# A change to a kernel

A Trainium2 kernel in raw Bass. Each change is traced through the code before it is run; then its result is given, and at the end why.

## The inputs

From the reference program:

~~~python
D_MODEL = 2048
BATCH = 1
SEQ = 256
DEPTH = 1
MIX_WIDTH = D_MODEL
POOL_WIDTH = MIX_WIDTH // 2
POOL_WINDOWS = (2, 4, 8, 16)
POOL_GROUP = POOL_WIDTH // len(POOL_WINDOWS)
FOX_WIDTH = MIX_WIDTH - POOL_WIDTH
FOX_HEADS = 8
FOX_HEAD_DIM = FOX_WIDTH // FOX_HEADS
Q_BLOCK = 128
IN_COLS = POOL_WIDTH + 3 * FOX_WIDTH + FOX_HEADS
N_MEM = 256
XATTN_HEADS = 4
XATTN_HEAD_DIM = D_MODEL // XATTN_HEADS
PEER_HEADS = 8
PEER_KEYS = 128
PEER_EXPERTS = PEER_KEYS * PEER_KEYS
PEER_QUERY_DIM = 256
PEER_HALF = PEER_QUERY_DIM // 2
PEER_TOPK = 16
PEER_TOKEN_CHUNK = 128
EPS = 1e-6
kernel_name = "hymba_pool_fox_peer_layer"
_drawn_inputs = setup_inputs
def setup_inputs(seed: int = 0) -> dict:
    key = jax.random.key(seed)
    ks = jax.random.split(key, 24)
    n = jax.random.normal
    D = D_MODEL
    f32 = jnp.float32
    return {
        "x": n(ks[0], (BATCH, SEQ, D), f32),
        "mem": n(ks[1], (BATCH, N_MEM, D), f32),
        "mix_norm": 1.0 + 0.05 * n(ks[2], (DEPTH, D), f32),
        "w_in": n(ks[3], (DEPTH, D, IN_COLS), f32) * D ** -0.5,
        "b_forget": 3.0 + 0.1 * n(ks[4], (DEPTH, FOX_HEADS), f32),
        "pool_w": n(ks[5], (DEPTH, len(POOL_WINDOWS), POOL_GROUP, POOL_GROUP), f32) * POOL_GROUP ** -0.5,
        "pool_scale": 1.0 + 0.1 * n(ks[6], (DEPTH, POOL_WIDTH), f32),
        "w_out": n(ks[7], (DEPTH, MIX_WIDTH, D), f32) * MIX_WIDTH ** -0.5,
        "xattn_norm": 1.0 + 0.05 * n(ks[8], (DEPTH, D), f32),
        "mem_norm": 1.0 + 0.05 * n(ks[9], (DEPTH, D), f32),
        "xattn_wq": n(ks[10], (DEPTH, D, D), f32) * D ** -0.5,
        "xattn_wk": n(ks[11], (DEPTH, D, D), f32) * D ** -0.5,
        "xattn_wv": n(ks[12], (DEPTH, D, D), f32) * D ** -0.5,
        "xattn_wo": n(ks[13], (DEPTH, D, D), f32) * D ** -0.5,
        "peer_norm": 1.0 + 0.05 * n(ks[14], (DEPTH, D), f32),
        "peer_wq": n(ks[15], (DEPTH, D, PEER_HEADS * PEER_QUERY_DIM), f32) * D ** -0.5,
        "peer_sub_keys": n(ks[16], (DEPTH, PEER_HEADS, 2, PEER_KEYS, PEER_HALF), f32) * PEER_HALF ** -0.5,
        "peer_u": n(ks[17], (DEPTH, PEER_EXPERTS, D), f32) * D ** -0.5,
        "peer_v": n(ks[18], (DEPTH, PEER_EXPERTS, D), f32) * 0.3,
        "final_norm": 1.0 + 0.05 * n(ks[19], (D,), f32),
    }
def setup_inputs(seed=0):
    import zlib
    import numpy as np
    out = dict(_drawn_inputs(seed))
    spreads = {}
    factors = {'b_forget': 24.424, 'xattn_norm': 5.683, 'mem_norm': 4.429, 'peer_norm': 6.705}
    for name, (base, spread) in spreads.items():
        noise = np.random.default_rng([zlib.crc32(name.encode()), seed]).standard_normal(out[name].shape)
        drawn = base * np.exp(spread * noise) if base else spread * noise
        out[name] = __import__('jax').numpy.asarray(drawn.astype(out[name].dtype))
    for name, factor in factors.items():
        out[name] = (out[name] * factor).astype(out[name].dtype)
    return out
~~~

## The kernel

This version passes the check below. Parts that the changes do not touch are left out, as marked.

~~~python
import concourse.bass as bass
from concourse import mybir
from contextlib import ExitStack
class Steps:
    def __init__(self, engine, semaphore, passed=None):
        self.engine, self.semaphore, self.passed, self.n = engine, semaphore, passed, 0
    def __call__(self, instruction, apart=False):
        instruction.then_inc(self.semaphore, 1)
        self.n, self.steps = self.n + 1, self.steps + 1
        self.engine.wait_ge(self.semaphore, self.n)
        if apart:
            self.engine.sem_inc(self.passed, 1)
# ... lines 13 to 23 left out
):
    F32, F32R, BF16, U32 = mybir.dt.float32, mybir.dt.float32r, mybir.dt.bfloat16, mybir.dt.uint32
    ALU, ACT, AX = mybir.AluOpType, mybir.ActivationFunctionType, mybir.AxisListType
    P = 128
    S, D = x.shape[1], x.shape[2]
    TT = S // P
    KT = D // P
    PW = pool_scale.shape[1]
    FH = b_forget.shape[1]
    FD = (D - PW) // FH
    WINDOWS = (2, 4, 8, 16)
    GT = PW // len(WINDOWS) // P
# ... lines 36 to 38 left out
    PH = peer_sub_keys.shape[1]
    KEYS = peer_sub_keys.shape[3]
    TOP = 16
    EPS = 1e-6
    LOW, MASKED = -3.0e38, -1.0e30
    assert TT == 2 and FD == P and XT == 4 and KEYS == P and S == mem.shape[1]
    CW, KC = 512, 2
    CH = KT // KC
    RING = 4
    HALF = CH // 2
    CT = CW // P
    assert HALF == RING
    ITEMS = {}
    at = 0
    for name, cols in (("in", PW + 3 * (D - PW)), ("k", D), ("v", D), ("out", D), ("q", D), ("o", D), ("peer", D)):
        ITEMS[name] = (at, cols // CW)
        at += cols // CW
    LAST = at - 1
    T_IN = (PW + 2 * (D - PW)) // CW
    GROUPS = TT * PH
# ... lines 59 to 61 left out
    KB = 1024
# ... lines 63 to 75 left out
    t2_hi, t2_lo = put("t2_hi", [P, KT, S], F32R, at_t2), put("t2_lo", [P, KT, S], F32R, at_t2 + 16 * KB)
    raw = put("raw", [P, RING, KC, CW], F32, at_raw)
    w_hi = put("w_hi", [P, RING, KC, CW], F32R, at_split)
    w_lo = put("w_lo", [P, RING, KC, CW], F32R, at_split + 16 * KB)
# ... lines 80 to 92 left out
    hn = put("hn", [P, TT, D], F32, at_k)
    foxT = put("foxT", [P, PW // P + 2 * FH, S], F32, at_v)
    memv = put("memv", [P, TT, D], F32, at_v)
    peer_gain = put("peer_gain", [P, D], F32, at_v)
    scores = put("scores", [P, TT, PH * 2 * KEYS], F32, at_v)
# ... lines 98 to 104 left out
    hs = put("hs", [P, 2, TT, CW], F32, at_f)
# ... lines 106 to 109 left out
    pq = put("pq", [P, 2, CT, S], F32, at_f)
# ... lines 111 to 123 left out
    G_MIX, G_MEM, G_X, G_PEER, G_POOL = 0, KT, 2 * KT, 3 * KT, 4 * KT
# ... lines 125 to 129 left out
    rstd = put("rstd", [P, TT], F32)
# ... lines 131 to 159 left out
    dots = put("dots", [P, 2, TOP], F32)
    acts = put("acts", [P, 2, TOP], F32)
# ... lines 162 to 165 left out
    w_q_r, w_o_r, w_peer_r = rows(xattn_wq), rows(xattn_wo), rows(peer_wq)
    u_rows, v_rows = peer_u.rearrange("o n d -> (o n) d"), peer_v.rearrange("o n d -> (o n) d")
    with ExitStack() as ctx:
        acc = ctx.enter_context(nc.psum_tensor("acc", [P, 2, 2, CW], F32))
        misc = ctx.enter_context(nc.psum_tensor("misc", [P, 4, CW], F32))
        def sem(name):
            return ctx.enter_context(nc.semaphore(name))
        mem_landed, small_landed, pool_landed = sem("mem_landed"), sem("small_landed"), sem("pool_landed")
        sk_landed, pgain_landed, fgain_landed, out_landed = sem("sk_landed"), sem("pgain_landed"), sem("fgain_landed"), sem("out_landed")
# ... lines 175 to 181 stand in the diff
        tr_ready, tr_hi, tr_lo = sem("tr_ready"), sem("tr_hi"), sem("tr_lo")
        f_done, fa_ready, fl_ready, cum_ready = sem("f_done"), sem("fa_ready"), sem("fl_ready"), sem("cum_ready")
        diff_ready, poolT_done = sem("diff_ready"), sem("poolT_done")
        qk_done, qk_read, fneg_ready, fexp_done, fp_ready = sem("qk_done"), sem("qk_read"), sem("fneg_ready"), sem("fexp_done"), sem("fp_ready")
        pT_done, pT_copied, fo_done, fo_hi, fo_lo = sem("pT_done"), sem("pT_copied"), sem("fo_done"), sem("fo_hi"), sem("fo_lo")
        h_copied = sem("h_copied")
        xs_done, xneg_ready, xexp_done, xp_ready = sem("xs_done"), sem("xneg_ready"), sem("xexp_done"), sem("xp_ready")
        xpT_done, xpT_copied, xo_done, xo_hi, xo_lo = sem("xpT_done"), sem("xpT_copied"), sem("xo_done"), sem("xo_hi"), sem("xo_lo")
        skT_done, skT_copied, ps_done, scores_ready = sem("skT_done"), sem("skT_copied"), sem("ps_done"), sem("scores_ready")
        u_landed = [sem(f"u_landed{s}") for s in range(4)]
        v_landed = [sem(f"v_landed{s}") for s in range(4)]
        routed, idx_v_ready, nbest_ready, gexp_done = sem("routed"), sem("idx_v_ready"), sem("nbest_ready"), sem("gexp_done")
        dot_done, gelu_done, wts_ready, diag_ready, v_used = sem("dot_done"), sem("gelu_done"), sem("wts_ready"), sem("diag_ready"), sem("v_used")
        y_gained, y_rstd = sem("y_gained"), sem("y_rstd")
        y_done, y_added, y_squared, y_var, y_root, y_ready = sem("y_done"), sem("y_added"), sem("y_squared"), sem("y_var"), sem("y_root"), sem("y_ready")
        dve_step, act_step, pool_step, passed = sem("dve_step"), sem("act_step"), sem("pool_step"), sem("passed")
        x_squared, table_ready, zero_ready, v_added, y_scaled = sem("x_squared"), sem("table_ready"), sem("zero_ready"), sem("v_added"), sem("y_scaled")
        block = ctx.enter_context(nc.Block())
# ... lines 200 to 205 stand in the diff
        PAIR0 = {"x": 0, "mem": PAIRS, "h1": 2 * PAIRS, "h2": 3 * PAIRS}
        BY_DVE = [k for k in range(TOP) if k % 3 == 2]
        BY_PE = [k for k in range(TOP) if k % 3 != 2]
        E0 = ITEMS["peer"][0]
# ... lines 210 to 212 left out
        def _(sp):
# ... lines 214 to 237 left out
            n0, items = ITEMS["o"]
            item(n0, w_o_r, 0, chunks=range(HALF))
            sp.wait_ge(xpT_done, XH)
            sp.dma_start(skraw[:, :, :], peer_sub_keys[0].rearrange("h c k d -> k (h c) d")).then_inc(sk_landed, 16)
            item(n0, w_o_r, 0, chunks=range(HALF, CH))
            sp.wait_ge(xo_done, 2 * XH)
            sp.dma_start(peer_gain[:, :], peer_norm[0:1, :].to_broadcast([P, D])).then_inc(pgain_landed, 16)
# ... lines 245 to 253 stand in the diff
                    sp.wait_ge((y_scaled, y_ready)[half], c + 1)
                    cols = slice(half * D // 2, (half + 1) * D // 2)
                    sp.dma_start(out[0, c * P:(c + 1) * P, cols], y_out[:, c, cols]).then_inc(out_landed, 16)
            sp.wait_ge(out_landed, 16 * 2 * TT)
        @block.gpsimd
        def _(pool):
# ... lines 260 to 263 left out
            def low_parts(n, half):
                for j in range(half * HALF, half * HALF + HALF, 2):
                    pool.wait_ge(hi_done, n * CH + (j + 1))
                    nc.gpsimd.tensor_tensor(w_lo[:, j % RING, :, :], raw[:, j % RING, :, :],
                                            w_hi[:, j % RING, :, :].bitcast(F32), ALU.subtract).then_inc(lo_even, 1)
# ... lines 269 to 287 left out
            def gather_u(p, q, k, fresh=False):
                if not (fresh and k < 4):
                    wait_apart(pool, dot_done, p * TOP + (k - 3))
                nc.gpsimd.indirect_dma_start(
                    out=u_ring[:, k % 4, :], out_offset=None, in_=u_rows,
                    in_offset=bass.IndirectOffsetOnAxis(ap=idx_u[:, q, k:k + 1], axis=0)).then_inc(u_landed[k % 4], 16)
            def gather_v(g, q, k, fresh=False):
                if not (fresh and k < 4):
                    wait_apart(pool, v_used, g * TOP + (k - 3))
# ... lines 297 to 308 stand in the diff
            pool.wait_ge(routed, 1)
            for part, ks in EARLY:
                if part is not None:
# ... lines 312 to 319 stand in the diff
            pool.wait_ge(idx_v_ready, GROUPS)
            for k in range(TOP):
                if k - 4 in BY_DVE:
                    pool.wait_ge(v_added, BY_DVE.index(k - 4) + 1)
                elif k >= 4:
                    pool.wait_ge(v_used, (GROUPS - 1) * TOP + BY_PE.index(k - 4) + 1)
                else:
                    pool.wait_ge(v_used, (GROUPS - 1) * TOP + k - 3)
# ... lines 328 to 331 left out
        def _(act):
            def high_parts(n, half, first=False, chunks=None):
                for j in chunks or range(half * HALF, half * HALF + HALF):
                    act.wait_ge(raw_landed[j % RING], n * (2 * 16) + 16 * (j // RING + 1))
                    if not first:
                        act.wait_ge(chunk_used, n * CH + (j - RING + 1))
                    nc.scalar.activation(w_hi[:, j % RING, :, :], raw[:, j % RING, :, :], ACT.Copy).then_inc(hi_done, 1)
# ... lines 339 to 386 left out
            for g in range(len(WINDOWS)):
                act.wait_ge(poolT_done, g + 1)
                for dt in range(GT):
                    col = G_POOL + g * GT + dt
                    ins = nc.scalar.activation(t1_hi[:, g * GT + dt, :], misc[:, g, dt * S:(dt + 1) * S], ACT.Copy,
                                               scale=gains[:, col:col + 1])
                ins.then_inc(tr_hi, 1)
            for p in range(PAIRS):
                act.wait_ge(tr_ready, PAIR0["mem"] + p + 1)
                for kk in range(2):
# ... lines 397 to 413 stand in the diff
                    for f in range(FH):
                        act.wait_ge(fo_done, f + 1)
                        nc.scalar.activation(t1_hi[:, PW // P + f, :], misc[:, 2 + f % 2, 0:S], ACT.Copy).then_inc(fo_hi, 1)
# ... lines 417 to 419 left out
            def residual_items(name, hi, gain, pair0, squares0):
                n0, items = ITEMS[name]
# ... lines 422 to 437 left out
            for i in range(items):
# ... lines 439 to 444 left out
                high_parts(n0 + i + 1, 0)
            x_exps(XH - 1)
            for u in range(2 * XH):
                act.wait_ge(xo_done, u + 1)
                nc.scalar.activation(t1_hi[:, 2 * u:2 * u + 2, :], xo_bank(u).rearrange("p (a s) -> p a s", a=2),
# ... lines 450 to 458 stand in the diff
                nc.scalar.activation(exps[:, :], best[:, :], ACT.Exp, bias=neg_best[:, 0:1],
                                     accum_out=exp_sum[:, 0:1]).then_inc(gexp_done, 1)
            def diagonals(g, q, fresh=False):
                act.wait_ge(wts_ready, g + 1)
                for k in range(TOP):
                    if not (fresh and k < 4):
                        act.wait_ge(v_used, g * TOP + (k - 3))
                    nc.scalar.activation(diag[:, k % 4, :], ident[:, :], ACT.Copy, scale=wts[:, q, k:k + 1]).then_inc(diag_ready, 1)
# ... lines 467 to 477 stand in the diff
                    act.wait_ge(y_added, 4 * c + i + 1)
                    if c or i >= 2:
                        act.wait_ge(y_squared, 4 * c + i - 1)
                    nc.scalar.activation(junk[:, i % 2, :], y_sum[:, c, i * CW:(i + 1) * CW], ACT.Square,
# ... lines 482 to 485 left out
                nc.scalar.activation(y_out[:, c, 0:D // 2], y_out[:, c, 0:D // 2], ACT.Copy, scale=rstd[:, c:c + 1]).then_inc(y_scaled, 1)
            gate_exp(0)
            for i in range(1, items):
# ... lines 489 to 495 stand in the diff
                period(b * 2 + 1, 1)
            finish(0)
            period(GROUPS - 2, 0)
            period(GROUPS - 1, 1, last=True)
            nc.scalar.activation(warm[:, :], zeros[:, 0:1], ACT.Sqrt).then_inc(table_ready, 1)
            act.wait_ge(wts_ready, GROUPS)
            for m, k in enumerate(BY_PE):
                act.wait_ge(v_used, (GROUPS - 1) * TOP + m - 3)
                nc.scalar.activation(diag[:, m % 4, :], ident[:, :], ACT.Copy, scale=wts[:, 1, k:k + 1]).then_inc(diag_ready, 1)
            finish(1)
        @block.vector
        def _(dve):
            step = Steps(dve, dve_step, passed=passed)
            def low_parts(n, half, chunks=None):
                for j in chunks or range(half * HALF + 1, half * HALF + HALF, 2):
                    dve.wait_ge(hi_done, n * CH + (j + 1))
                    nc.vector.tensor_tensor(w_lo[:, j % RING, :, :], raw[:, j % RING, :, :],
                                            w_hi[:, j % RING, :, :].bitcast(F32), ALU.subtract).then_inc(lo_odd, 1)
# ... lines 514 to 521 left out
            def pair_lo(done, count, bank, hi, lo, kt, gain):
                dve.wait_ge(done, count)
                for kk in range(2):
                    ins = nc.vector.scalar_tensor_tensor(
                        lo[:, bass.ds(kt + kk, 1), :], misc[:, bank:bank + 1, kk * S:(kk + 1) * S],
                        gains[:, bass.ds(kt + (gain + kk), 1)], hi[:, bass.ds(kt + kk, 1), :].bitcast(F32),
# ... lines 528 to 539 stand in the diff
            nc.vector.memset(warm[:, :], 0.0).then_inc(zero_ready, 1)
            nc.vector.memset(wf_hi[:, :, :].bitcast(F32), 0.0).then_inc(zero_ready, 1)
# ... lines 542 to 557 left out
            nc.vector.tensor_tensor(wf_lo[:, :, 0:FH], wf[:, :, :], wf_hi[:, :, 0:FH].bitcast(F32), ALU.subtract).then_inc(wf_ready, 1)
            dve.wait_ge(inv_ready, 1)
            step(nc.vector.reciprocal(inv[:, :, :], inv[:, :, :]))
            with dve.Fori(0, T_IN // 2) as b:
# ... lines 562 to 569 stand in the diff
            dve.wait_ge(fa_ready, 1)
            step(nc.vector.tensor_scalar(fz[:, :], fz[:, :], 0.0, None, ALU.min))
# ... lines 572 to 587 left out
            window_diff(3)
            window_diff(2)
# ... lines 590 to 597 stand in the diff
            step(nc.vector.tensor_tensor_scan(fa[:, :], fones[:, :], fz[:, :], 0.0, ALU.mult, ALU.add))
            step(nc.vector.tensor_scalar(cum[:, :], fa[:, :], -1.0 / FSCALE, None, ALU.mult))
            step(nc.vector.tensor_copy(cum_hi[:, :], cum[:, :]))
            nc.vector.tensor_tensor(cum_lo[:, :], cum[:, :], cum_hi[:, :].bitcast(F32), ALU.subtract).then_inc(cum_ready, 1)
            nc.vector.tensor_copy(sel_r[:, :, :], sel[:, :, :]).then_inc(cum_ready, 1)
# ... lines 603 to 610 stand in the diff
                    u = f * TT + t
                    dve.wait_ge(qk_done, u + 1)
                    nc.vector.tensor_tensor_reduce(
                        out=foxs[:, f, t * P:(2 * t + 1) * P], in0=misc[:, u % 4, 0:(t + 1) * P], in1=mask[:, (1 - t) * P:2 * P],
                        scale=1.0, scalar=LOW, op0=ALU.add, op1=ALU.max, accum_out=fmax[:, f, t:t + 1]).then_inc(qk_read, 1)
            dve.wait_ge(qk_read, FH * TT)
            nc.vector.tensor_scalar(fneg[:, :, :], fmax[:, :, :], -FSCALE, None, ALU.mult).then_inc(fneg_ready, 1)
            for g in range(len(WINDOWS)):
                dve.wait_ge(tr_hi, PAIRS + g + 1)
                for dt in range(GT):
                    col = G_POOL + g * GT + dt
                    ins = nc.vector.scalar_tensor_tensor(
                        t1_lo[:, g * GT + dt, :], misc[:, g, dt * S:(dt + 1) * S], gains[:, col:col + 1],
                        t1_hi[:, g * GT + dt, :].bitcast(F32), ALU.mult, ALU.subtract)
                ins.then_inc(tr_lo, 1)
            for p in range(PAIRS):
                pair_lo(tr_hi, PAIRS + 4 + p + 1, p % 4, t2_hi, t2_lo, 2 * p, G_MEM)
            n0, items = ITEMS["k"]
            def key_items(b):
# ... lines 630 to 637 stand in the diff
            for f in range(FH):
                for t in range(TT):
                    part = foxs[:, f, t * P:(2 * t + 1) * P]
                    ins = nc.vector.tensor_scalar(part, part, frec[:, f, t:t + 1], None, ALU.mult)
                ins.then_inc(fp_ready, 1)
            key_items(1)
            for f in range(FH + 1):
# ... lines 645 to 647 left out
                if f:
                    dve.wait_ge(fo_hi, f)
                    kt = PW // P + f - 1
                    nc.vector.tensor_tensor(t1_lo[:, kt, :], misc[:, 2 + (f - 1) % 2, 0:S], t1_hi[:, kt, :].bitcast(F32),
                                            ALU.subtract).then_inc(fo_lo, 1)
            n0, items = ITEMS["v"]
            with dve.Fori(0, items // 2) as b:
# ... lines 655 to 662 stand in the diff
            def residual_items(name, hi, lo, gain, pair0):
                n0, items = ITEMS[name]
                for i in range(items):
                    low_parts(n0 + i, 1)
                    if i:
                        turn_lo(pair0, i - 1, hi, lo, gain)
                    elif name == "o":
# ... lines 670 to 679 stand in the diff
                    dve.wait_ge(xs_done, i * TT + t + 1)
                    step(nc.vector.tensor_reduce(xmax[:, q, t:t + 1], misc[:, 2 * q + t, 0:S], AX.X, ALU.max))
                    nc.vector.tensor_scalar(xneg[:, q, t:t + 1], xmax[:, q, t:t + 1], xfac[:, t:t + 1], -1.0,
                                            ALU.mult, ALU.mult).then_inc(xneg_ready, 1)
# ... lines 684 to 691 left out
            n0, items = ITEMS["q"]
            for i in range(items):
# ... lines 694 to 696 left out
                    x_norm(i - 1)
                else:
# ... lines 699 to 706 stand in the diff
            def xo_low(u):
                dve.wait_ge(xo_hi, u + 1)
# ... lines 709 to 717 left out
                x_turned(hd)
            for u in range(2 * XH - 4, 2 * XH):
# ... lines 720 to 740 stand in the diff
                step(nc.vector.max(maxima[:, 0:8], values), apart=True)
                nc.vector.max_index(places[:, 0:8], maxima[:, 0:8], values)
# ... lines 743 to 753 stand in the diff
                nc.vector.tensor_scalar(neg_best[:, :], best[:, 0:1], -1.0, None, ALU.mult).then_inc(nbest_ready, 1)
                nc.vector.tensor_scalar(ab[:, 0, :], pos[:, :], 4, None, ALU.logical_shift_right)
                step(nc.vector.tensor_scalar(ab[:, 1, :], pos[:, :], TOP - 1, None, ALU.bitwise_and))
                step(nc.vector.tensor_tensor(hot[:, :, :, :].rearrange("p a k i -> p (a k) i"),
                                             ab[:, :, :].rearrange("p a k -> p (a k)").unsqueeze(2).to_broadcast([P, 2 * TOP, TOP]),
                                             iota[:, :].unsqueeze(1).to_broadcast([P, 2 * TOP, TOP]), ALU.is_equal))
                step(nc.vector.tensor_tensor(hot[:, :, :, :], hot[:, :, :, :],
                                             top_at[:, :, :].unsqueeze(2).to_broadcast([P, 2, TOP, TOP]), ALU.mult))
# ... lines 762 to 767 stand in the diff
            ROUTE_STEPS = 1 + 2 * 4 + 1 + 4 + 1 + 3 + 2
            def weights(g, q, fresh=False):
                dve.wait_ge(gelu_done, g + 1)
                if not fresh:
                    dve.wait_ge(diag_ready, g * TOP - (TOP - 1))
                nc.vector.tensor_tensor(wts[:, q, :], acts[:, q, :], gate[:, q, :], ALU.mult).then_inc(wts_ready, 1)
            def dot_products(g, q, c, ks, first=False):
                for k in ks:
                    dve.wait_ge(u_landed[k % 4], g * (16 * TOP // 4) + 16 * (k // 4 + 1))
                    if not (first and k == 0):
                        dve.wait_ge(dot_done, g * TOP + k)
                    nc.vector.tensor_tensor_reduce(out=product[:, :], in0=u_ring[:, k % 4, :], in1=hn[:, c, :], scale=1.0, scalar=0.0,
                                                   op0=ALU.mult, op1=ALU.add, accum_out=dots[:, q, k:k + 1]).then_inc(dot_done, 1)
            def period(g, q, c, next_c, next_head, second=False, last=False):
                if not second:
                    for s in range(4):
                        dve.wait_ge(v_landed[s], g * (16 * TOP // 4) - 16 * TOP // 4)
                dve.wait_ge(routed, g + 1)
# ... lines 786 to 794 stand in the diff
                for i in range(4):
                    bank = misc[:, i, :] if c == 0 else acc[:, i // 2, i % 2, :]
                    nc.vector.tensor_tensor(y_sum[:, c, i * CW:(i + 1) * CW], bank, base[:, c, i * CW:(i + 1) * CW],
# ... lines 798 to 803 left out
                nc.vector.tensor_scalar(ss[:, c:c + 1], ss[:, c:c + 1], 1.0 / D, EPS, ALU.mult, ALU.add).then_inc(y_var, 1)
                dve.wait_ge(y_root, c + 1)
                nc.vector.reciprocal(rstd[:, c:c + 1], rt[:, c:c + 1]).then_inc(y_rstd, 1)
                dve.wait_ge(y_rstd, c + 1)
                nc.vector.scalar_tensor_tensor(y_out[:, c, D // 2:D], y_sum[:, c, D // 2:D], rstd[:, c:c + 1], final_gain[:, D // 2:D],
                                               ALU.mult, ALU.mult).then_inc(y_ready, 1)
            def two_periods(b, c, next_c, last=False):
# ... lines 811 to 837 stand in the diff
                two_periods(i + 1, 0, 0)
            step.leave(HB - 2)
            two_periods(HB - 1, 0, 1)
            with dve.Fori(0, HB - 1) as i:
# ... lines 842 to 855 left out
        def _(pe):
            def chunk_ready(n, j):
                pe.wait_ge((lo_even, lo_odd)[j % 2], n * HALF + (j // 2 + 1))
            def products(n, q, hi, lo, turned, between=None, ready=None):
                pe.wait_ge(acc_free, n + 1)
                for j in range(CH):
                    if ready is not None:
                        pe.wait_ge(ready[0], ready[1] + j + 1)
                    chunk_ready(n, j)
                    s = j % RING
                    for kk in range(KC):
                        kt = j * KC + kk
                        first, last = kt == 0, kt == KT - 1
                        if turned:
                            for ct in range(CT):
                                o = acc[:, q, ct // 2, ct % 2 * S:(ct % 2 + 1) * S]
                                wh, wl = (w[:, s, kk, ct * P:(ct + 1) * P] for w in (w_hi, w_lo))
                                nc.tensor.matmul(o, wh, hi[:, kt, :], start=first and ct % 2 == 0, stop=False, skip_group_check=True)
                                nc.tensor.matmul(o, wh, lo[:, kt, :], start=False, stop=False, skip_group_check=True)
                                ins = nc.tensor.matmul(o, wl, hi[:, kt, :], start=False, stop=last and ct % 2 == 1, skip_group_check=True)
                        else:
                            for t in range(TT):
                                o = acc[:, q, t, :]
                                xh, xl = (a[:, kt, t * P:(t + 1) * P] for a in (hi, lo))
                                nc.tensor.matmul(o, xh, w_hi[:, s, kk, :], start=first, stop=False)
                                nc.tensor.matmul(o, xh, w_lo[:, s, kk, :], start=False, stop=False)
                                ins = nc.tensor.matmul(o, xl, w_hi[:, s, kk, :], start=False, stop=last)
# ... lines 883 to 890 stand in the diff
                for kk in range(2):
                    for t in range(TT):
                        ins = nc.tensor.transpose(misc[:, bank, kk * S + t * P:kk * S + (t + 1) * P], src(t, kk), ident[:, :])
                ins.then_inc(tr_ready, 1)
            pe.wait_ge(consts, 1)
            pe.wait_ge(small_landed, 16 * 7)
            nc.tensor.transpose(misc[:, 3, 0:NG], gain_rows[:, :], ident[0:NG, 0:NG]).then_inc(gains_T, 1)
# ... lines 898 to 965 left out
            def turn(name, pair0, i):
                pe.wait_ge(acc_free, ITEMS[name][0] + i + 3)
                for p in range(2):
                    transposes(None, 2 * (i % 2) + p, lambda t, kk: hs[:, i % 2, t, (2 * p + kk) * P:(2 * p + kk + 1) * P],
                               tr_lo, pair0 + 4 + 2 * i + p - 3)
# ... lines 971 to 1018 left out
            for i in range(items):
                products(n0 + i, i % 2, t2_hi, t2_lo, True, ready=None if i else (tr_lo, PAIR0["h1"] + 4),
                         between=(lambda: x_scores(i - 1)) if i else (lambda: turn("out", PAIR0["h1"], ITEMS["out"][1] - 1)))
# ... lines 1022 to 1024 left out
            for hd in range(XH):
                x_values(hd)
# ... lines 1027 to 1052 stand in the diff
                    nc.tensor.matmul(o, zeros[:, 0:P], zeros[:, :], start=True, stop=False)
                with pe.Fori(c * PH, (c + 1) * PH - c) as g:
                    for k in range(TOP):
                        pe.wait_ge(v_landed[k % 4], g * (16 * TOP // 4) + 16 * (k // 4 + 1))
                        pe.wait_ge(diag_ready, g * TOP + (k + 1))
                        for n, o in enumerate(banks):
                            ins = nc.tensor.matmul(o, diag[:, k % 4, :], v_ring[:, k % 4, n * CW:(n + 1) * CW], start=False, stop=False)
# ... lines 1060 to 1091 left out
~~~

## The check

Each version is built for the chip and then run in the instruction-level simulator with its race detector on. The run must end, and the outputs must be finite and agree with the reference within bounds. A version can fail by a data race, a semaphore race, a deadlock, NaN or inf, wrong values, a read of memory that it has not written, or a refusal by the build. The simulator fills memory that was never written with NaN and refuses most reads of bytes that still belong to an earlier tile.

## Change 1, to the kernel above

~~~diff
--- before.py
+++ after.py
@@ -175,7 +175,7 @@
         x_landed = [sem(f"x_landed{t}") for t in range(TT)]
         raw_landed = [sem(f"raw_landed{s}") for s in range(RING)]
         hi_done, lo_even, lo_odd, chunk_used = sem("hi_done"), sem("lo_even"), sem("lo_odd"), sem("chunk_used")
-        acc_done, acc_free = sem("acc_done"), sem("acc_free")
+        acc_free, half_read = sem("acc_free"), sem("half_read")
         consts, gains_T, gains_ready, wf_hi_done, wf_ready = sem("consts"), sem("gains_T"), sem("gains_ready"), sem("wf_hi_done"), sem("wf_ready")
         inv_ready = sem("inv_ready")
         squares, var_ready, root_ready, rstd_ready, normed_ready = sem("squares"), sem("var_ready"), sem("root_ready"), sem("rstd_ready"), sem("normed_ready")
@@ -200,6 +200,12 @@
         def wait_apart(engine, semaphore, value):
             engine.wait_ge(semaphore, value)
             engine.sem_inc(passed, 1)
+        HW = CW // 2
+        WKC = KC * CW // HW
+        FIRST = ITEMS["peer"][0]
+        def head_chunk(slot, kt, col, width):
+            at = kt * HW + col
+            return slot[:, at // CW, at % CW:at % CW + width]
         def xo_bank(u):
             return acc[:, 1, u % 2, :] if u % 4 < 2 else misc[:, u % 4, :]
         PAIRS = KT // 2
@@ -245,9 +251,14 @@
             with sp.Fori(1, items) as i:
                 item(i + n0, w_o_r, i)
             n0, items = ITEMS["peer"]
-            with sp.Fori(0, items) as i:
+            for j in range(CH):
+                sp.wait_ge((lo_even, lo_odd)[j % 2], n0 * HALF + (j // 2 - 1))
+                kt = j % HALF * WKC
+                sp.dma_start(raw[:, j % RING, :, :].rearrange("p k (a c) -> p (k a) c", c=HW),
+                             w_peer_r[:, kt:kt + WKC, j // HALF * HW:(j // HALF + 1) * HW]).then_inc(raw_landed[j % RING], 16)
+            with sp.Fori(1, items) as i:
                 item(i + n0, w_peer_r, i)
-            sp.wait_ge(scores_ready, items)
+            sp.wait_ge(scores_ready, items + 1)
             sp.dma_start(final_gain[:, :], final_norm.rearrange("(o d) -> o d", o=1).to_broadcast([P, D])).then_inc(fgain_landed, 16)
             for c in range(TT):
                 for half in range(2):
@@ -297,12 +308,12 @@
                 nc.gpsimd.indirect_dma_start(
                     out=v_ring[:, k % 4, :], out_offset=None, in_=v_rows,
                     in_offset=bass.IndirectOffsetOnAxis(ap=idx_v[:, q, k:k + 1], axis=0)).then_inc(v_landed[k % 4], 16)
-            def period(p, q, second=False):
+            def period(p, q):
                 pool.wait_ge(routed, p + 1)
                 pool.wait_ge(idx_v_ready, p)
                 for k in range(TOP):
                     gather_u(p, q, k)
-                    gather_v(p - 1, 1 - q, k, fresh=second)
+                    gather_v(p - 1, 1 - q, k)
             n0, _ = ITEMS["peer"]
             low_parts(n0, 1)
             low_parts(n0 + 1, 0)
@@ -312,8 +323,12 @@
                     low_parts(*part)
                 for k in ks:
                     gather_u(0, 0, k, fresh=True)
-            pool.wait_ge(acc_done, LAST + 1)
-            period(1, 1, second=True)
+            pool.wait_ge(idx_v_ready, 1)
+            pool.wait_ge(chunk_used, LAST * CH + CH)
+            pool.wait_ge(routed, 2)
+            for k in range(TOP):
+                gather_v(0, 0, k, fresh=True)
+                gather_u(1, 1, k)
             with pool.Fori(1, GROUPS // 2) as b:
                 period(b * 2, 0)
                 period(b * 2 + 1, 1)
@@ -397,17 +412,21 @@
                     ins = nc.scalar.activation(t2_hi[:, 2 * p + kk, :], misc[:, p % 4, kk * S:(kk + 1) * S], ACT.Copy,
                                                scale=gains[:, G_MEM + 2 * p + kk:G_MEM + 2 * p + kk + 1])
                 ins.then_inc(tr_hi, 1)
-            high_parts(ITEMS["k"][0], 1)
-            high_parts(ITEMS["k"][0] + 1, 0)
+            n0, _ = ITEMS["k"]
+            high_parts(n0, 1)
+            high_parts(n0 + 1, 0)
             act.wait_ge(fneg_ready, 1)
             for f in range(FH):
+                if f == FH // 2:
+                    high_parts(n0 + 1, 1)
                 for t in range(TT):
                     part = foxs[:, f, t * P:(2 * t + 1) * P]
                     nc.scalar.activation(part, part, ACT.Exp, bias=fneg[:, f, t:t + 1], scale=FSCALE,
                                          accum_out=fsum[:, f, t:t + 1]).then_inc(fexp_done, 1)
+            high_parts(n0 + 2, 0)
             for name in ("k", "v"):
                 n0, items = ITEMS[name]
-                with act.Fori(int(name == "k"), items) as i:
+                with act.Fori(2 if name == "k" else 0, items) as i:
                     high_parts(i + n0, 1)
                     high_parts(i + (n0 + 1), 0)
                 if name == "k":
@@ -450,9 +469,10 @@
                                      ACT.Copy).then_inc(xo_hi, 1)
             residual_items("o", t2_hi, G_PEER, PAIR0["h2"], 8)
             n0, items = ITEMS["peer"]
-            high_parts(n0, 1)
             turn_hi(PAIR0["h2"], ITEMS["o"][1] - 1, t2_hi, G_PEER)
+            high_parts(n0, 1, chunks=(HALF,))
             root(4)
+            high_parts(n0, 1, chunks=range(HALF + 1, CH))
             high_parts(n0 + 1, 0)
             def gate_exp(g):
                 act.wait_ge(nbest_ready, g + 1)
@@ -467,11 +487,12 @@
             def gelu(g, q):
                 act.wait_ge(dot_done, g * TOP + TOP)
                 nc.scalar.activation(acts[:, q, :], dots[:, q, :], ACT.Gelu).then_inc(gelu_done, 1)
-            def period(p, q, first=False, second=False, last=False):
-                if not last:
+            def period(p, q, second=False, last=False):
+                if not last and not second:
                     gate_exp(p + 1)
-                if not first:
-                    diagonals(p - 1, 1 - q, fresh=second)
+                diagonals(p - 1, 1 - q, fresh=second)
+                if second:
+                    gate_exp(p + 1)
                 gelu(p, q)
             def finish(c):
                 for i in range(4):
@@ -489,7 +510,8 @@
                 high_parts(n0 + i, 1)
                 if i < items - 1:
                     high_parts(n0 + i + 1, 0)
-            period(0, 0, first=True)
+            gate_exp(1)
+            gelu(0, 0)
             period(1, 1, second=True)
             with act.Fori(1, GROUPS // 2 - 1) as b:
                 period(b * 2, 0)
@@ -528,12 +550,12 @@
                         ALU.mult, ALU.subtract)
                 ins.then_inc(tr_lo, 1)
             def evacuate(n, q, dst):
-                dve.wait_ge(acc_done, n + 1)
+                dve.wait_ge(chunk_used, n * CH + CH)
                 nc.vector.tensor_copy(dst, acc[:, q, :, :]).then_inc(acc_free, 1)
             def transposed(q):
                 return acc[:, q, :, :].rearrange("p b (c s) -> p (b c) s", s=S)
             def evacuate_T(n, q, dst):
-                dve.wait_ge(acc_done, n + 1)
+                dve.wait_ge(chunk_used, n * CH + CH)
                 nc.vector.tensor_copy(dst, transposed(q)).then_inc(acc_free, 1)
             dve.wait_ge(consts, 1)
             dve.sem_inc(acc_free, 2)
@@ -562,8 +584,9 @@
                 for q in range(2):
                     n = b * 2 + q
                     low_parts(n, 1)
-                    low_parts(n + 1, 0)
+                    low_parts(n + 1, 0, chunks=(1,))
                     evacuate_T(n, q, foxT[:, bass.ds(n * CT, CT), :])
+                    low_parts(n + 1, 0, chunks=(3,))
             dve.wait_ge(f_done, 1)
             step(nc.vector.tensor_scalar(fz[:, :], misc[0:FH, 0, 0:S], bf[:, 0:1], None, ALU.add))
             nc.vector.scalar_tensor_tensor(fa[:, :], fz[:, :], -1.0, fz[:, :], ALU.mult, ALU.max).then_inc(fa_ready, 1)
@@ -590,8 +613,9 @@
             low_parts(T_IN, 1)
             reciprocal_root(2, 4 * TT)
             nc.vector.tensor_scalar(normed[:, 0, :], normed[:, 0, :], rstd[:, 0:1], None, ALU.mult).then_inc(normed_ready, 1)
-            low_parts(T_IN + 1, 0)
+            low_parts(T_IN + 1, 0, chunks=(1,))
             evacuate(T_IN, 0, foxv[:, :, 0:CW])
+            low_parts(T_IN + 1, 0, chunks=(3,))
             dve.wait_ge(fl_ready, 1)
             step(nc.vector.tensor_tensor(fz[:, :], fz[:, :], fe[:, :], ALU.subtract))
             dve.wait_ge(consts, 6)
@@ -603,8 +627,9 @@
             low_parts(T_IN + 1, 1)
             window_diff(1)
             window_diff(0)
-            low_parts(T_IN + 2, 0)
+            low_parts(T_IN + 2, 0, chunks=(1,))
             evacuate(T_IN + 1, 1, foxv[:, :, CW:2 * CW])
+            low_parts(T_IN + 2, 0, chunks=(3,))
             dve.wait_ge(consts, 6)
             for f in range(FH):
                 for t in range(TT):
@@ -630,8 +655,9 @@
                 for q in range(2):
                     i = b * 2 + q
                     low_parts(i + n0, 1)
-                    low_parts(i + (n0 + 1), 0)
+                    low_parts(i + (n0 + 1), 0, chunks=(1,))
                     evacuate_T(i + n0, q, memk[:, bass.ds(i * CT, CT), :])
+                    low_parts(i + (n0 + 1), 0, chunks=(3,))
             key_items(0)
             dve.wait_ge(fexp_done, FH * TT)
             step(nc.vector.reciprocal(frec[:, :, :], fsum[:, :, :]))
@@ -655,8 +681,9 @@
                 for q in range(2):
                     i = b * 2 + q
                     low_parts(i + n0, 1)
-                    low_parts(i + (n0 + 1), 0)
+                    low_parts(i + (n0 + 1), 0, chunks=(1,))
                     evacuate(i + n0, q, memv[:, :, bass.ds(i * CW, CW)])
+                    low_parts(i + (n0 + 1), 0, chunks=(3,))
             def turn_lo(pair0, i, hi, lo, gain):
                 for p in range(2):
                     pair_lo(tr_hi, pair0 + 4 + 2 * i + p + 1, 2 * (i % 2) + p, hi, lo, 4 * i + 2 * p, gain)
@@ -670,10 +697,11 @@
                         for p in range(4):
                             dve.wait_ge(skT_done, p + 1)
                             nc.vector.tensor_copy(skT[:, 4 * p:4 * p + 4, :], misc[:, p, :].rearrange("p (a s) -> p a s", a=4)).then_inc(skT_copied, 1)
-                    low_parts(n0 + i + 1, 0)
-                    dve.wait_ge(acc_done, n0 + i + 1)
+                    low_parts(n0 + i + 1, 0, chunks=(1,))
+                    dve.wait_ge(chunk_used, (n0 + i) * CH + CH)
                     nc.vector.tensor_tensor(hs[:, i % 2, :, :], acc[:, i % 2, :, :], h[:, :, i * CW:(i + 1) * CW],
                                             ALU.add).then_inc(acc_free, 1)
+                    low_parts(n0 + i + 1, 0, chunks=(3,))
             def x_max(i):
                 q = i % 2
                 for t in range(TT):
@@ -699,8 +727,9 @@
                     turn_lo(PAIR0["h1"], ITEMS["out"][1] - 1, t2_hi, t2_lo, G_X)
                     reciprocal_root(3, 2 * 4 * TT)
                     step(nc.vector.tensor_scalar(xfac[:, :], rstd[:, :], XSCALE, None, ALU.mult))
-                low_parts(n0 + i + 1, 0)
+                low_parts(n0 + i + 1, 0, chunks=(1,))
                 evacuate_T(n0 + i, i % 2, qs[:, i % 2, :, :])
+                low_parts(n0 + i + 1, 0, chunks=(3,))
             def x_turned(hd):
                 dve.wait_ge(xpT_done, hd + 1)
                 nc.vector.tensor_copy(xpT[:, hd % 2, :, :], misc[:, hd % 2, :].rearrange("p (m s) -> p m s", m=TT)).then_inc(xpT_copied, 1)
@@ -720,21 +749,19 @@
                 xo_low(u)
             residual_items("o", t2_hi, t2_lo, G_PEER, PAIR0["h2"])
             n0, items = ITEMS["peer"]
-            low_parts(n0, 1)
             turn_lo(PAIR0["h2"], ITEMS["o"][1] - 1, t2_hi, t2_lo, G_PEER)
             reciprocal_root(4, 3 * 4 * TT)
-            dve.wait_ge(pgain_landed, 16)
-            dve.wait_ge(h_copied, 8)
-            for t in range(TT):
-                step(nc.vector.scalar_tensor_tensor(hn[:, t, :], h[:, t, :], rstd[:, t:t + 1], peer_gain[:, :], ALU.mult, ALU.mult))
-            low_parts(n0 + 1, 0)
-            def peer_scores(i):
-                q = i % 2
+            low_parts(n0, 1, chunks=(HALF + 1,))
+            def peer_scores(b):
+                at, width = (b * HW, HW) if b < 2 else ((b - 1) * CW, CW)
                 for t in range(TT):
-                    dve.wait_ge(ps_done, i * TT + t + 1)
-                    ins = nc.vector.tensor_scalar(scores[:, t, i * CW:(i + 1) * CW], misc[:, 2 * q + t, :], rstd[:, t:t + 1], None, ALU.mult)
+                    dve.wait_ge(ps_done, b * TT + t + 1)
+                    ins = nc.vector.tensor_scalar(scores[:, t, at:at + width], misc[:, 2 * (b % 2) + t, 0:width],
+                                                  rstd[:, t:t + 1], None, ALU.mult)
                 ins.then_inc(scores_ready, 1)
-            evacuate_T(n0, 0, pq[:, 0, :, :])
+            dve.wait_ge(chunk_used, n0 * CH + HALF)
+            nc.vector.tensor_copy(pq[:, 0, 0:2, :], acc[:, 0, 0, :].rearrange("p (c s) -> p c s", s=S)).then_inc(half_read, 1)
+            low_parts(n0, 1, chunks=(HALF + 3,))
             peer_scores(0)
             dve.wait_ge(scores_ready, 1)
             def top16(values, left, maxima, places):
@@ -743,11 +770,13 @@
                 step(nc.vector.match_replace(left, maxima[:, 0:8], values, LOW), apart=True)
                 step(nc.vector.max(maxima[:, 8:16], left), apart=True)
                 step(nc.vector.max_index(places[:, 8:16], maxima[:, 8:16], left), apart=True)
-            def route(g, q, c, head):
+            def route(g, q, c, head, amid=None):
                 step(nc.vector.tensor_copy(cur[:, :, :], scores[:, c, bass.ds(head * (2 * KEYS), 2 * KEYS)].rearrange("p (a k) -> p a k", a=2)),
                      apart=True)
                 for a in range(2):
                     top16(cur[:, a, :], rest[:, a, :], top[:, a, :], top_at[:, a, :])
+                    if a == 0 and amid is not None:
+                        amid()
                 step(nc.vector.tensor_tensor(cand[:, :, :], top[:, 0, :].unsqueeze(2).to_broadcast([P, TOP, TOP]),
                                              top[:, 1, :].unsqueeze(1).to_broadcast([P, TOP, TOP]), ALU.add), apart=True)
                 top16(cand[:, :, :].rearrange("p a b -> p (a b)"), cand_rest[:, :, :].rearrange("p a b -> p (a b)"), best, pos)
@@ -762,6 +791,7 @@
                 step(nc.vector.tensor_reduce(picked[:, :, :], hot[:, :, :, :], AX.X, ALU.add))
                 nc.vector.scalar_tensor_tensor(idx_u[:, q, :], picked[:, 0, :], float(KEYS), picked[:, 1, :],
                                                ALU.mult, ALU.add).then_inc(routed, 1)
+            def gates(g, q):
                 dve.wait_ge(gexp_done, g + 1)
                 step(nc.vector.reciprocal(exp_rec[:, :], exp_sum[:, :]))
                 step(nc.vector.tensor_scalar(gate[:, q, :], exps[:, :], exp_rec[:, 0:1], None, ALU.mult))
@@ -786,9 +816,12 @@
                 nc.vector.tensor_copy(idx_v[:, q, :], idx_u[:, q, :]).then_inc(idx_v_ready, 1)
                 weights(g - 1, 1 - q, fresh=second)
                 dve.wait_ge(wts_ready, g)
+                if second:
+                    dot_products(g, q, c, range(0, 4))
                 if not last:
                     route(g + 1, 1 - q, next_c, next_head)
-                dot_products(g, q, c, range(TOP))
+                    gates(g + 1, 1 - q)
+                dot_products(g, q, c, range(4 if second else 0, TOP))
             def finish(c):
                 dve.wait_ge(y_done, c + 1)
                 base = h if c == 0 else y_sum
@@ -811,27 +844,43 @@
                 head = b * 2 - c * PH
                 period(b * 2, 0, c, c, head + 1)
                 period(b * 2 + 1, 1, c, next_c, (head + 2) if next_c == c else 0, last=last)
-            route(0, 0, 0, 0)
+            def expert_input(t):
+                dve.wait_ge(pgain_landed, 16)
+                dve.wait_ge(h_copied, 8)
+                step(nc.vector.scalar_tensor_tensor(hn[:, t, :], h[:, t, :], rstd[:, t:t + 1], peer_gain[:, :], ALU.mult, ALU.mult))
+            route(0, 0, 0, 0, amid=lambda: low_parts(n0 + 1, 0, chunks=(1,)))
+            dve.wait_ge(routed, 1)
             nc.vector.tensor_copy(idx_v[:, 0, :], idx_u[:, 0, :]).then_inc(idx_v_ready, 1)
+            dve.wait_ge(chunk_used, n0 * CH + CH)
+            nc.vector.tensor_copy(pq[:, 0, 2:4, :], acc[:, 0, 1, :].rearrange("p (c s) -> p c s", s=S)).then_inc(acc_free, 1)
+            low_parts(n0 + 1, 0, chunks=(3,))
+            gates(0, 0)
+            expert_input(0)
             low_parts(n0 + 1, 1)
             dot_products(0, 0, 0, range(0, 3), first=True)
-            low_parts(n0 + 2, 0)
+            low_parts(n0 + 2, 0, chunks=(1,))
             evacuate_T(n0 + 1, 1, pq[:, 1, :, :])
+            low_parts(n0 + 2, 0, chunks=(3,))
+            peer_scores(1)
             dot_products(0, 0, 0, range(3, 5))
             low_parts(n0 + 2, 1)
-            peer_scores(1)
+            peer_scores(2)
             dot_products(0, 0, 0, range(5, 8))
-            low_parts(n0 + 3, 0)
+            low_parts(n0 + 3, 0, chunks=(1,))
             evacuate_T(n0 + 2, 0, pq[:, 0, :, :])
+            low_parts(n0 + 3, 0, chunks=(3,))
             dot_products(0, 0, 0, range(8, 10))
-            low_parts(n0 + 3, 1)
-            peer_scores(2)
-            dot_products(0, 0, 0, range(10, 12))
-            route(1, 1, 0, 1)
+            route(1, 1, 0, 1, amid=lambda: low_parts(n0 + 3, 1, chunks=(HALF + 1,)))
+            low_parts(n0 + 3, 1, chunks=(HALF + 3,))
+            peer_scores(3)
+            dot_products(0, 0, 0, range(10, 13))
+            gates(1, 1)
             evacuate_T(n0 + 3, 1, pq[:, 1, :, :])
-            peer_scores(3)
-            dot_products(0, 0, 0, range(12, 16))
+            dot_products(0, 0, 0, range(13, 16))
+            peer_scores(4)
+            dve.wait_ge(scores_ready, 5)
             period(1, 1, 0, 0, 2, second=True)
+            expert_input(1)
             HB = PH // 2
             with dve.Fori(0, HB - 2) as i:
                 step.enter(i, 2 * ROUTE_STEPS)
@@ -883,8 +932,6 @@
                     ins.then_inc(chunk_used, 1)
                     if j == HALF - 1 and between is not None:
                         between()
-                pe.wait_ge(chunk_used, n * CH + CH)
-                pe.sem_inc(acc_done, 1)
             def transposes(pair, bank, src, free=None, count=0):
                 if free is not None:
                     pe.wait_ge(free, count)
@@ -1027,26 +1074,47 @@
                 if hd + 2 < XH:
                     x_turn(hd + 2)
             residual_items("o", t1_hi, t1_lo, PAIR0["h2"], ready=(xo_lo, 0), first=sub_keys)
-            def p_scores(i):
-                q = i % 2
-                pe.wait_ge(acc_free, ITEMS["peer"][0] + i + 3)
-                if i >= 2:
-                    pe.wait_ge(scores_ready, i - 1)
+            def p_scores(b):
+                if b == 0:
+                    pe.wait_ge(half_read, 1)
+                    i, cs = 0, range(0, 2)
+                else:
+                    i, cs = b - 1, (range(CT) if b > 1 else range(2, CT))
+                    pe.wait_ge(acc_free, ITEMS["peer"][0] + i + 3)
+                if b >= 2:
+                    pe.wait_ge(scores_ready, b - 1)
                 for t in range(TT):
-                    for c in range(CT):
-                        ins = nc.tensor.matmul(misc[:, 2 * q + t, c * KEYS:(c + 1) * KEYS], pq[:, q, c, t * P:(t + 1) * P],
+                    for c in cs:
+                        at = (c - cs[0]) * KEYS
+                        ins = nc.tensor.matmul(misc[:, 2 * (b % 2) + t, at:at + KEYS], pq[:, i % 2, c, t * P:(t + 1) * P],
                                                skT[:, i * CT + c, :], start=True, stop=True)
                     ins.then_inc(ps_done, 1)
             n0, items = ITEMS["peer"]
-            products(n0, 0, t2_hi, t2_lo, True, ready=(tr_lo, PAIR0["h2"] + 4),
-                     between=lambda: turn("o", PAIR0["h2"], ITEMS["o"][1] - 1))
-            pe.wait_ge(skT_copied, 4)
-            p_scores(0)
-            products(n0 + 1, 1, t2_hi, t2_lo, True)
-            products(n0 + 2, 0, t2_hi, t2_lo, True, between=lambda: p_scores(1))
-            products(n0 + 3, 1, t2_hi, t2_lo, True, between=lambda: p_scores(2))
-            p_scores(3)
-            pe.wait_ge(scores_ready, items)
+            pe.wait_ge(acc_free, n0 + 1)
+            for j in range(CH):
+                head, s = j // HALF, j % RING
+                if head == 0:
+                    pe.wait_ge(tr_lo, PAIR0["h2"] + 4 + (j + 1) * WKC // 2)
+                chunk_ready(n0, j)
+                for kk in range(WKC):
+                    kt = j % HALF * WKC + kk
+                    for ct in range(2):
+                        o = acc[:, 0, head, ct * S:(ct + 1) * S]
+                        wh, wl = (head_chunk(w[:, s], kk, ct * P, P) for w in (w_hi, w_lo))
+                        nc.tensor.matmul(o, wh, t2_hi[:, kt, :], start=kt == 0 and ct == 0, stop=False, skip_group_check=True)
+                        nc.tensor.matmul(o, wh, t2_lo[:, kt, :], start=False, stop=False, skip_group_check=True)
+                        ins = nc.tensor.matmul(o, wl, t2_hi[:, kt, :], start=False, stop=kt == KT - 1 and ct == 1, skip_group_check=True)
+                ins.then_inc(chunk_used, 1)
+                if j == 0:
+                    turn("o", PAIR0["h2"], ITEMS["o"][1] - 1)
+                if j == HALF:
+                    pe.wait_ge(skT_copied, 4)
+                    p_scores(0)
+            products(n0 + 1, 1, t2_hi, t2_lo, True, between=lambda: p_scores(1))
+            products(n0 + 2, 0, t2_hi, t2_lo, True, between=lambda: p_scores(2))
+            products(n0 + 3, 1, t2_hi, t2_lo, True, between=lambda: p_scores(3))
+            p_scores(4)
+            pe.wait_ge(scores_ready, items + 1)
             for c in range(TT):
                 banks = [misc[:, n, :] for n in range(4)] if c == 0 else [acc[:, n // 2, n % 2, :] for n in range(4)]
                 for o in banks:
~~~

### Trace

1. Hunks, in order.
 - Semaphores: `acc_done` removed, `half_read` added.
 - `HW`, `WKC`, `FIRST`, `head_chunk`: a chunk reshaped to 4 k-tiles of 256 columns.
 - SP: peer item 0 loaded per head into `raw`; final wait `scores_ready` at items + 1.
 - Pool: first v period written out, waiting on `chunk_used`.
 - ACT: k-item high parts moved among the fox exps; `turn_hi` before both parts of `high_parts(n0, 1)`; `gate_exp` and `diagonals` reordered for the second period.
 - DVE evacuations wait on `chunk_used`; low chunks 1 and 3 split around them.
 - DVE peer start: `hn` computation moved into `expert_input(t)`, head 0 scored early, `peer_scores(b)` for five blocks, `route` split from `gates`, new schedule.
 - PE: `acc_done` post removed, `p_scores(b)` regrouped, peer item 0 written out (banks acc[0,0], acc[0,1], misc 0 to 3).

2. Constants: KT=16, CH=8, HALF=RING=4, CT=4, HW=256, WKC=4. Items: in 0 to 7, k from 8, v 12, out 16, q 20, o 24, peer 28. LAST=31, GROUPS=16, PAIRS=8.

3. Does `chunk_used` replace `acc_done`? The old post followed `pe.wait_ge(chunk_used, n * CH + CH)`, the same value now awaited by DVE. The increment rides on the last matmul of the chunk, and the Trainium skill (TensorE page) states that matmuls complete in program order, so both banks of the item are written. `products` for n+2 still waits `acc_free`. Closed.

4. Are the SP loads safe over the `raw` ring? Chunk j of item 28 waits for `n0 * HALF + (j // 2 - 1)`. For j=0 that is 111, the third even low of item 27, chunk 4, which occupied slot 0. For j=4 it is 113, chunk 0 of item 28. For j=7, odd, 114, chunk 3. Each is the previous owner of the slot. `raw_landed` gains 16 per chunk, so ACT's `n * 32 + 16 * (j // RING + 1)` is met twice per slot. The rearranged destination is [128,4,256], and the source has 4 k-tiles by 256 columns. `head_chunk` with kk=3, ct=1 gives at=896, so row 1, columns 384:512. Closed.

5. PE on item 28: j=0 waits `tr_lo` at 24+4+2=30, pairs 0 and 1, and k-tiles 0 to 3 are used. j=3 waits 36, pairs 6 and 7. Those come from `turn("o", ...)`, now at j == 0, and DVE's `turn_lo`, which precedes every remaining low of item 28. ACT's `turn_hi` comes before its chunk 4. No cycle here. Head 0 fills acc[0,0] and head 1 acc[0,1], each with its own start at kt == 0 and ct == 0. DVE copies acc[0,0] after `chunk_used` 228 while PE writes acc[0,1], another bank. Closed.

6. Can PE stall in `p_scores(0)` at j=4? It waits `half_read` 1. DVE's path there is low chunk 5 (ACT chunk 5 needs `chunk_used` 226) and then `chunk_used` 228, both behind j=3. Then low chunk 7 needs ACT chunk 7 at 228. No cycle. Blocks: b=1 waits `acc_free` 31, meaning item 28 fully read; b=3 waits 33 and `scores_ready` 2; b=4 waits 34 and 3. Banks 2*(b%2)+t are reused only after the block two earlier has been read. Closed.

7. `pq` and `hs` both stand at `at_f`. Is the copying of `hs` finished when DVE writes pq[:,0,0:2], now that the `h_copied` wait has moved later? The copy into `h` is in left-out lines, so this cannot be settled here. pq[:,1] is written after `expert_input(0)`, which waits `h_copied` 8.

8. Who owns the bytes of the moved read `peer_gain`? The placements are:
 `memv = put("memv", [P, TT, D], F32, at_v)`
 `peer_gain = put("peer_gain", [P, D], F32, at_v)`
 `scores = put("scores", [P, TT, PH * 2 * KEYS], F32, at_v)`
 These lines are consecutive, with no change of `at_v` between them. The last argument is a byte offset, as `at_t2 + 16 * KB` shows for `t2_lo`. So `scores[:, 0, :]`, 2048 fp32 or 8 KiB, covers exactly the 8 KiB of `peer_gain`.

9. Which comes first? The old DVE code ran `dve.wait_ge(pgain_landed, 16)` and both `hn` steps before `peer_scores(0)`. The new order after `reciprocal_root(4, ...)` is low chunk 5, the half copy, low chunk 7, then `peer_scores(0)`, which writes `scores[:, t, 0:256]`. For t=0 this lands on peer_gain columns 0:256. Only after `route(0, ...)` does `expert_input(0)` wait `pgain_landed` and read `peer_gain`.

10. Does anything else order the `peer_gain` load before that write? SP issues it after `xo_done`, incrementing only `pgain_landed`. SP then goes on to the o loads and the peer loads without waiting on it. The Trainium skill (DMA page) says that DMAs through the same engine are not ordered and that the full completion semaphore is the ordering. No other printed line waits on `pgain_landed`. The DMA write of peer_gain[:, 0:256] and DVE's `tensor_scalar` write of scores[:, 0, 0:256] therefore go to the same bytes with no wait on `pgain_landed` between them.

11. Even with the load landed early, the values fail. `expert_input(0)` reads 256 columns of head 0 scores as gains. `expert_input(1)` runs after `peer_scores(4)`, when all 2048 columns of scores[:, 0] are written, so the gain for hn[:, 1] is wholly scores. The error feeds every expert dot product.

12. Remaining places. The Pool sequence waits `idx_v_ready` 1, `chunk_used` 256, `routed` 2; `gather_v` for k=4 needs `v_used` 1, reached through `diagonals(0, 0, fresh)`, which now runs before `gate_exp(2)`. DVE in the second period does 4 dot products before `route(2)`. `gather_u(1, 1, 0)` to k=3 need `dot_done` 13 to 16, already passed. `route` plus `gates` keep the same step total as before. ACT's k items run n0 second half, n0+1 both halves, n0+2 first half, then Fori from 2: none skipped.

13. Weighing. The gain buffer shares its bytes with the scores. Moving the `pgain_landed` wait behind `peer_scores(0)` leaves a DMA write and a vector write likely unordered, and this is met first, at `peer_scores(0)`, whatever the timing. Wrong values in `hn` would follow with certainty if the race were not reported. The forecast is a data race on the `peer_gain`/`scores` bytes.

Verdict before the run: it fails with a data race (chance of passing: 3 in 100).

### Result

The version read memory that it had not written, or went out of bounds.

~~~text
RuntimeError: Attempt to read data for sbuf tensor peer_gain_73 (id: 30) accessed memory that's potentially conflicting with
  - scores_74 (line 73, 
~~~

## Trying a fix

Steps 8 to 11 found this fault. The message, cut after "line 73", names `peer_gain_73` as the tensor read and `scores_74` as the conflicting one. The repair reads the gain before `peer_scores(0)`; copying it into `hn[:, 1, :]` keeps both expert inputs late. Step 7's moved `h_copied` wait is mended likewise.

~~~diff
--- before.py
+++ after.py
@@ -760,7 +760,10 @@
                                                   rstd[:, t:t + 1], None, ALU.mult)
                 ins.then_inc(scores_ready, 1)
+            dve.wait_ge(h_copied, 8)
             dve.wait_ge(chunk_used, n0 * CH + HALF)
             nc.vector.tensor_copy(pq[:, 0, 0:2, :], acc[:, 0, 0, :].rearrange("p (c s) -> p c s", s=S)).then_inc(half_read, 1)
             low_parts(n0, 1, chunks=(HALF + 3,))
+            dve.wait_ge(pgain_landed, 16)
+            step(nc.vector.tensor_copy(hn[:, 1, :], peer_gain[:, :]))
             peer_scores(0)
             dve.wait_ge(scores_ready, 1)
@@ -846,7 +849,5 @@
                 period(b * 2 + 1, 1, c, next_c, (head + 2) if next_c == c else 0, last=last)
             def expert_input(t):
-                dve.wait_ge(pgain_landed, 16)
-                dve.wait_ge(h_copied, 8)
-                step(nc.vector.scalar_tensor_tensor(hn[:, t, :], h[:, t, :], rstd[:, t:t + 1], peer_gain[:, :], ALU.mult, ALU.mult))
+                step(nc.vector.scalar_tensor_tensor(hn[:, t, :], h[:, t, :], rstd[:, t:t + 1], hn[:, 1, :], ALU.mult, ALU.mult))
             route(0, 0, 0, 0, amid=lambda: low_parts(n0 + 1, 0, chunks=(1,)))
             dve.wait_ge(routed, 1)
~~~

The only read of `peer_gain` now follows its landing, and `step` completes it before `scores` is written. `expert_input(0)` reads the copy in `hn[:, 1, :]`; `expert_input(1)` scales it in place, and until then no dot product takes `c` 1. The copy adds one step outside the counted loops and needs no new bytes. Waiting for `h_copied` before the `pq` write should not block. A second fault in the new schedule, behind the first stop, is the main risk. Chance of passing: 66 in 100.

The patched version deadlocked.

~~~text
DeadlockException: Deadlock detected!
simulate(): machine quiescent with 15 timeline(s) still parked — deadlock:
  Core 0: PL waits for DVE, DVE waits for ACT, ACT waits for PE, PE waits for PL.
  The program has branches, so an instruction said to be still to come may never run.
  Core 0: PL is stuck at I-914 (EventSemaphore, just before kernel.py:302): dot_done (Sem175) is 20 and must be >= 21. DVE I-10094 (ISA, kernel.py:812) would add 1, but comes 4 instructions after I-3777, where DVE is stuck; 139 more instructi
~~~

### A second try, on top of the first

The run shows the `peer_gain` fault gone and a deadlock that it hid. Pool waits for `dot_done` 21, which is `1 * TOP + (k - 3)` in `gather_u(1, 1, 8)`. DVE has made 16 + 4 and likely waits in `gates(2, 0)` for `gexp_done` 3. Change 1 put `gate_exp(2)` behind `diagonals(0, 0, fresh=True)` on ACT. That stalls at k = 13 for `v_used` 10, since PE lacks v row 9, which Pool gathers only after u row 8 of group 1. Step 12 missed this: k = 15 needs `v_used` 12, thus `gather_v(0, 0, 11)`, behind `gather_u(1, 1, 10)` and `dot_done` 23. DVE must finish the dots without ACT's late exponential. Moving `gates` behind them in the second period does so, keeping ACT's new order and the early `route`.

~~~diff
--- before.py
+++ after.py
@@ -824,6 +824,9 @@
                 if not last:
                     route(g + 1, 1 - q, next_c, next_head)
+                    if not second:
+                        gates(g + 1, 1 - q)
+                dot_products(g, q, c, range(4 if second else 0, TOP))
+                if second:
                     gates(g + 1, 1 - q)
-                dot_products(g, q, c, range(4 if second else 0, TOP))
             def finish(c):
                 dve.wait_ge(y_done, c + 1)
~~~

Dots 4 to 15 wait for the gathers of u and no longer for ACT's exponential, and the gathers of v, interleaved with them on Pool, wait for PE and so for the diagonals, so `dot_done` reaches 32, ACT leaves `diagonals`, and `gexp_done` reaches 3. `best` and `exps` are not rewritten before `gates(2, 0)` has waited. Its two steps stay outside the counted loops, so totals hold. The other periods keep `gate_exp` ahead of `diagonals`. A race or deadlock later in the left-out lines remains possible. Chance of passing: 80 in 100.

The patched version passed the check.

The run confirms the second patch; both faults are cured in the simulator (the patched version was not run on a chip). "DVE must finish the dots" is too strong: by the try's own count `dot_done` 23, seven dots, is enough. Given up is `gates(2, 0)` ahead of dots 4 to 15. The earlier `h_copied` wait was never tested alone, and since the copy is in left-out lines it may be more order than needed.

## Why change 1 failed

Two rules decide. The first is the check's own: most reads of bytes that still belong to another tile are refused. `peer_gain` and `scores` are both placed at `at_v`, and before the change both `hn` steps stood ahead of `peer_scores(0)`, so the gain was last read before any score was written.

The second is that no ring of waits may close. Before the change ACT ran `gate_exp(p + 1)` ahead of the diagonals in every period that had one. The exponential that DVE awaited then did not depend on the v gathers of its own period, which Pool interleaves with u gathers that need DVE's dot products of that period. After the change, in the second period alone, it did.

On a chip, by the code alone, harm follows when the load lands before `peer_scores(0)`: scores would serve as gains in 256 columns for token tile 0. For tile 1 it would be all 2048, if `expert_input(1)` were reached, but it stands behind the second period and its deadlock.

The trace in hindsight. Steps 8, 9 and 11 found the shared bytes and the late read. Step 13 went wrong: "this is met first, at `peer_scores(0)`", with wrong values as the fallback. It assumed that the load would be reported as a race, and forgot the check's line about bytes of another tile, by which the read in step 11 is refused if no race is reported first. No race from step 10 was reported by the first run; the patched version waits for `pgain_landed` ahead of `peer_scores(0)`.

Step 12 passed over the deadlock that the first try laid bare. It followed `gather_v` only to k=4 and `v_used` 1, and noted that `gather_u(1, 1, 0)` to k=3 have their dots. It did not follow the rings to the rows where four dot products are too few. The patched version runs `gates` behind the dot products in that one period and leaves ACT's new order alone.

To carry over. When a read is moved later past a write to a buffer that shares any of its bytes, compare the placements and forecast a refused read as well as a possible race. When an engine's work is reordered around a wait, run the ring counts of all the engines through the middle trips, not only the first four.
